# Reordering of operand splits and block products for the first two weight pairs of the MLP up projection

A Trainium2 kernel in Tile, reviewed for correctness before it was run.

## The reference

~~~python
import math
import jax
import jax.numpy as jnp
from jax import lax
import numpy as np
D_MODEL = 1024
BATCH = 1
SEQ = 1024
DEPTH = 1
HYENA_WIDTH = D_MODEL // 2
ATTN_WIDTH = D_MODEL - HYENA_WIDTH
ATTN_HEAD_DIM = 64
ATTN_HEADS = ATTN_WIDTH // (2 * ATTN_HEAD_DIM)
IN_WIDTH = 3 * HYENA_WIDTH + 3 * ATTN_WIDTH
FILTER_EMB_DIM = 33
FILTER_ORDER = 64
FILTER_TARGET = 1e-2
FILTER_FAST_DECAY_PCT = 0.3
FILTER_SLOW_DECAY_PCT = 1.5
D_FF = 4 * D_MODEL
ROPE_THETA = 10000.0
Q_BLOCK = 128
NORM_EPS = 1e-6
SUBLN_EPS = 1e-5
kernel_name = 'hybrid_hyena_diffattn_encoder_block'
F32 = jnp.float32
def rms_norm(x, gain, eps=NORM_EPS):
    xf = x.astype(F32)
    y = xf * lax.rsqrt(jnp.mean(xf * xf, axis=-1, keepdims=True) + eps)
    return (y * gain.astype(F32)).astype(x.dtype)
def short_conv_centred(u, w, b):
    L = u.shape[1]
    up = jnp.pad(u, ((0, 0), (1, 1), (0, 0)))
    return up[:, 0:L] * w[0] + up[:, 1:L + 1] * w[1] + up[:, 2:L + 2] * w[2] + b
def hyena_positional_features(L):
    bands = (FILTER_EMB_DIM - 1) // 2
    t = jnp.linspace(0.0, 1.0, L, dtype=F32)[:, None]
    w = (2.0 * math.pi / L) * jnp.arange(L, dtype=F32)[:, None]
    f = jnp.linspace(1e-4, bands - 1, bands, dtype=F32)[None, :]
    fw = f * w
    return jnp.concatenate([t, jnp.cos(fw), -jnp.sin(fw)], axis=-1)
def hyena_decay_window(L):
    t = jnp.linspace(0.0, 1.0, L, dtype=F32)[:, None]
    max_decay = math.log(FILTER_TARGET) / FILTER_FAST_DECAY_PCT
    min_decay = math.log(FILTER_TARGET) / FILTER_SLOW_DECAY_PCT
    deltas = jnp.linspace(min_decay, max_decay, HYENA_WIDTH, dtype=F32)[None, :]
    return jnp.exp(-t * jnp.abs(deltas))
def implicit_filters(z, decay, w1, b1, w2, b2, w3, b3, w4, freq):
    freq = freq.astype(F32)
    h = jnp.sin(freq * (z @ w1.astype(F32) + b1.astype(F32)))
    h = jnp.sin(freq * (h @ w2.astype(F32) + b2.astype(F32)))
    h = jnp.sin(freq * (h @ w3.astype(F32) + b3.astype(F32)))
    h = (h @ w4.astype(F32)).reshape(z.shape[0], 2, HYENA_WIDTH)
    h = h * decay[:, None, :]
    return h[:, 0], h[:, 1]
def fft_conv(u, h):
    L = u.shape[1]
    n = 2 * L
    uf = jnp.fft.rfft(u, n=n, axis=1)
    hf = jnp.fft.rfft(h, n=n, axis=0)
    return jnp.fft.irfft(uf * hf[None], n=n, axis=1)[:, :L]
def bidirectional_long_conv(u, h_fwd, h_bwd, bias):
    u32 = u.astype(F32)
    y_fwd = fft_conv(u32, h_fwd)
    y_bwd = jnp.flip(fft_conv(jnp.flip(u32, axis=1), h_bwd), axis=1)
    return y_fwd + y_bwd + u32 * bias.astype(F32)
def hyena_mixer(u, conv_w, conv_b, h_fwd, h_bwd, filt_bias):
    u = short_conv_centred(u, conv_w, conv_b)
    x0, x1, v = jnp.split(u, 3, axis=-1)
    y = bidirectional_long_conv(v * x1, h_fwd, h_bwd, filt_bias)
    return (y * x0.astype(F32)).astype(u.dtype)
def rope_tables(L):
    inv = ROPE_THETA ** (-jnp.arange(0, ATTN_HEAD_DIM, 2, dtype=F32) / ATTN_HEAD_DIM)
    ang = jnp.arange(L, dtype=F32)[:, None] * inv[None, :]
    ang = jnp.concatenate([ang, ang], axis=-1)
    return jnp.cos(ang), jnp.sin(ang)
def apply_rope(x, cos, sin):
    x = x.astype(F32)
    x1, x2 = jnp.split(x, 2, axis=-1)
    rot = jnp.concatenate([-x2, x1], axis=-1)
    return x * cos[None, :, None, None, :] + rot * sin[None, :, None, None, :]
def differential_attention(q, k, v, lam):
    B, S = q.shape[0], q.shape[1]
    nb = S // Q_BLOCK
    qb = q.reshape(B, nb, Q_BLOCK, ATTN_HEADS, 2, ATTN_HEAD_DIM).transpose(1, 0, 3, 4, 2, 5)
    kt = k.transpose(0, 2, 3, 1, 4)
    vt = v.astype(F32).transpose(0, 2, 1, 3)
    def block(q_blk):
        s = jnp.einsum('bhcqd,bhcsd->bhcqs', q_blk, kt)
        p = jax.nn.softmax(s, axis=-1)
        w = p[:, :, 0] - lam * p[:, :, 1]
        return jnp.einsum('bhqs,bhse->bhqe', w, vt)
    o = lax.map(block, qb)
    return o.transpose(1, 0, 3, 2, 4).reshape(B, S, ATTN_HEADS, 2 * ATTN_HEAD_DIM)
def setup_inputs(seed: int = 0) -> dict:
    key = jax.random.key(seed)
    ks = jax.random.split(key, 32)
    def nrm(k, shape, std):
        return std * jax.random.normal(k, shape, F32)
    def gain(k, n):
        return 1.0 + nrm(k, (DEPTH, n), 0.01)
    return {
        'x': jax.random.normal(ks[0], (BATCH, SEQ, D_MODEL), F32),
        'attn_pre_gain': gain(ks[1], D_MODEL),
        'attn_post_gain': gain(ks[2], D_MODEL),
        'w_in': nrm(ks[3], (DEPTH, D_MODEL, IN_WIDTH), D_MODEL ** -0.5),
        'conv_w': nrm(ks[4], (DEPTH, 3, 3 * HYENA_WIDTH), 3 ** -0.5),
        'conv_b': nrm(ks[5], (DEPTH, 3 * HYENA_WIDTH), 0.02),
        'filt_w1': nrm(ks[6], (DEPTH, FILTER_EMB_DIM, FILTER_ORDER), FILTER_EMB_DIM ** -0.5),
        'filt_b1': nrm(ks[7], (DEPTH, FILTER_ORDER), 0.1),
        'filt_w2': nrm(ks[8], (DEPTH, FILTER_ORDER, FILTER_ORDER), FILTER_ORDER ** -0.5),
        'filt_b2': nrm(ks[9], (DEPTH, FILTER_ORDER), 0.1),
        'filt_w3': nrm(ks[10], (DEPTH, FILTER_ORDER, FILTER_ORDER), FILTER_ORDER ** -0.5),
        'filt_b3': nrm(ks[11], (DEPTH, FILTER_ORDER), 0.1),
        'filt_w4': nrm(ks[12], (DEPTH, FILTER_ORDER, 2 * HYENA_WIDTH), 0.02),
        'filt_freq': 1.0 + nrm(ks[13], (DEPTH, FILTER_ORDER), 0.01),
        'filt_bias': nrm(ks[14], (DEPTH, HYENA_WIDTH), 1.0),
        'lam_q1': nrm(ks[15], (DEPTH, ATTN_HEAD_DIM), 0.1),
        'lam_k1': nrm(ks[16], (DEPTH, ATTN_HEAD_DIM), 0.1),
        'lam_q2': nrm(ks[17], (DEPTH, ATTN_HEAD_DIM), 0.1),
        'lam_k2': nrm(ks[18], (DEPTH, ATTN_HEAD_DIM), 0.1),
        'subln_gain': gain(ks[19], 2 * ATTN_HEAD_DIM),
        'w_out': nrm(ks[20], (DEPTH, HYENA_WIDTH + ATTN_WIDTH, D_MODEL), (HYENA_WIDTH + ATTN_WIDTH) ** -0.5),
        'mlp_pre_gain': gain(ks[21], D_MODEL),
        'mlp_post_gain': gain(ks[22], D_MODEL),
        'w_up': nrm(ks[23], (DEPTH, D_MODEL, D_FF), D_MODEL ** -0.5),
        'w_down': nrm(ks[24], (DEPTH, D_FF, D_MODEL), D_FF ** -0.5),
    }
def reference(x, attn_pre_gain, attn_post_gain, w_in, conv_w, conv_b, filt_w1, filt_b1, filt_w2, filt_b2,
              filt_w3, filt_b3, filt_w4, filt_freq, filt_bias, lam_q1, lam_k1, lam_q2, lam_k2, subln_gain,
              w_out, mlp_pre_gain, mlp_post_gain, w_up, w_down):
    B, S, _ = x.shape
    z = hyena_positional_features(S)
    decay = hyena_decay_window(S)
    cos, sin = rope_tables(S)
    scale = ATTN_HEAD_DIM ** -0.5
    for l in range(DEPTH):
        h = rms_norm(x, attn_pre_gain[l])
        proj = h @ w_in[l]
        u_hy = proj[..., :3 * HYENA_WIDTH]
        q, k, v = jnp.split(proj[..., 3 * HYENA_WIDTH:], 3, axis=-1)
        h_fwd, h_bwd = implicit_filters(z, decay, filt_w1[l], filt_b1[l], filt_w2[l], filt_b2[l],
                                        filt_w3[l], filt_b3[l], filt_w4[l], filt_freq[l])
        y_hy = hyena_mixer(u_hy, conv_w[l], conv_b[l], h_fwd, h_bwd, filt_bias[l])
        q = apply_rope(q.reshape(B, S, ATTN_HEADS, 2, ATTN_HEAD_DIM), cos, sin) * scale
        k = apply_rope(k.reshape(B, S, ATTN_HEADS, 2, ATTN_HEAD_DIM), cos, sin)
        v = v.reshape(B, S, ATTN_HEADS, 2 * ATTN_HEAD_DIM)
        lam_init = 0.8 - 0.6 * math.exp(-0.3 * l)
        lam = (jnp.exp(jnp.sum(lam_q1[l].astype(F32) * lam_k1[l].astype(F32)))
               - jnp.exp(jnp.sum(lam_q2[l].astype(F32) * lam_k2[l].astype(F32))) + lam_init)
        o = differential_attention(q, k, v, lam)
        o = rms_norm(o, subln_gain[l], SUBLN_EPS) * (1.0 - lam_init)
        y_attn = o.reshape(B, S, ATTN_WIDTH).astype(x.dtype)
        mix = jnp.concatenate([y_hy, y_attn], axis=-1) @ w_out[l]
        x = x + rms_norm(mix, attn_post_gain[l])
        h = rms_norm(x, mlp_pre_gain[l])
        y = jnp.square(jax.nn.relu(h @ w_up[l])) @ w_down[l]
        x = x + rms_norm(y, mlp_post_gain[l])
    return x
_first_inputs = setup_inputs
def setup_inputs(seed=0):
    import zlib
    import numpy as np
    out = dict(_first_inputs(seed))
    spreads = {}
    factors = {'attn_pre_gain': 10.722,
     'attn_post_gain': 38.949,
     'filt_freq': 8.0,
     'lam_k1': 21.609,
     'lam_k2': 37.626,
     'subln_gain': 64.0,
     'mlp_pre_gain': 52.516,
     'mlp_post_gain': 61.947,
     'conv_b': 5.595,
     'lam_q1': 5.043,
     'lam_q2': 3.303}
    for name, (base, spread) in spreads.items():
        noise = np.random.default_rng([zlib.crc32(name.encode()), seed]).standard_normal(out[name].shape)
        drawn = base * np.exp(spread * noise) if base else spread * noise
        out[name] = jnp.asarray(drawn.astype(out[name].dtype))
    for name, factor in factors.items():
        out[name] = (out[name] * factor).astype(out[name].dtype)
    return out
_narrow_inputs = setup_inputs
def setup_inputs(seed=0):
    out = dict(_narrow_inputs(seed))
    wider = {'attn_post_gain': 5.67,
     'lam_k2': 12.0,
     'subln_gain': 12.0,
     'mlp_pre_gain': 6.35,
     'mlp_post_gain': 7.49}
    for name, times in wider.items():
        mean = out[name].mean()
        out[name] = (mean + times * (out[name] - mean)).astype(out[name].dtype)
    return out
_drawn_inputs = setup_inputs
def setup_inputs(seed=0):
    import zlib
    import numpy as np
    out = dict(_drawn_inputs(seed))
    spreads = {}
    factors = {'lam_k2': 8.0, 'subln_gain': 8.0, 'conv_b': 2.673}
    for name, (base, spread) in spreads.items():
        noise = np.random.default_rng([zlib.crc32(name.encode()), seed]).standard_normal(out[name].shape)
        drawn = base * np.exp(spread * noise) if base else spread * noise
        out[name] = jnp.asarray(drawn.astype(out[name].dtype))
    for name, factor in factors.items():
        out[name] = (out[name] * factor).astype(out[name].dtype)
    return out
~~~

## The kernel before

This version deadlocked:

~~~text
DeadlockException: Deadlock detected!
Tile wS4_0_6221 (needed by I-6222, InstActivation from kernel.py::1145) is waiting for a slot of tag 'T' of pool 'S' (bufs=8); all of that tag's slots are held by h2T00_5270, h2T01_5271, h2T10_5272, h2T11_5273, h2T20_5274, h2T21_5275, xT2f0_6011, xT2f1_6012.
If the tiles on a line above must be live at the same time, raise bufs= for their tag or give some of them another tag.
  line 1448, in kernel: with tile.TileContext(nc, schedule_with_timeline_sim=True) as tc:
~~~

Parts that the change does not touch are left out, as marked.

~~~python
import math
import concourse.bass as bass
import concourse.tile as tile
from concourse import mybir
from concourse.masks import make_identity
from concourse._compat import with_exitstack
F32 = mybir.dt.float32
F32R = mybir.dt.float32r
I32 = mybir.dt.int32
AF = mybir.ActivationFunctionType
ALU = mybir.AluOpType
AX = mybir.AxisListType
PSUM = bass.MemoryType.PSUM
P = 128
D = 1024
L = 1024
KT = D // P
HW = 512
NH = 4
DH = 64
NF = 32
EPS = 1e-6
SUB_EPS = 1e-5
ORDER = (4, 8, "mlp", 5, 9, "s0", 6, 10, "s1", 7, 11)
LAG = 2
LAG2 = 4
CONV_LAG = 8.0
EHS = "PV"
EWG = ("VPPVVVVVV", "PPVVVVVVV")
EWU = ("V" * 9, "V" * 9)
EUV = "VPVPVPVV"
ELV = "PP"
EIV = "PPP"
EYC = "AP"
EWO = "PP"
EWL = "AV"
WL = 5
PSTEP = (11, 12, 15, 16, 19, 20, 23, 24)
VSTEP = (0, 1, 2, 3, 4, 5, 6, 7)
WSTEP = (25, 26, 27, 28, 29, 31, 32, 33)
NB = (1, 3)
LAGW = 2
SPL = (2, 1)
LDI = 3
STK = 3
TAIL = ((0, 0, (0, 1)), (1, 0, (2, 3)), (2, 0, (4, 5)), (3, 0, (6,)), (4, 1, (0, 1, 2, 3)), (5, 0, (7,)), (5, 1, (4, 5, 6, 7)))
LASTCUT = ((0, 512), (512, 256), (768, 256))
ET = mybir.EngineType
MAN = {ET.PE, ET.DVE, ET.Activation}
HALF = math.sqrt(0.5)
LAM_INIT = 0.8 - 0.6 * math.exp(0.0)
MAGIC = 12582912.0
PI_LO = 3.1415925
# ... lines 54 to 57 left out
def encoder_block(ctx, tc, a, out):
# ... lines 59 to 61 left out
    V = nc.vector
    G = nc.gpsimd
    cp = ctx.enter_context(tc.tile_pool(name="cp", bufs=1))
    sm = ctx.enter_context(tc.tile_pool(name="sm", bufs=4))
    S = ctx.enter_context(tc.tile_pool(name="S", bufs=1))
    ps = ctx.enter_context(tc.tile_pool(name="ps", bufs=1, space=PSUM))
    turn = [0]
    NBUF = {"A": 32, "B": 12, "W": 6, "T": 8, "U": 6}
    def slot(tag, shape, dt, name):
        return S.tile(shape, dt, tag=tag, bufs=NBUF[tag], name=name)
    def bank(name, tag=None):
# ... lines 73 to 75 left out
        return ps.tile([P, 512], F32, tag=tag, bufs=2 if tag == "t" else 1, name=name)
    def bank2(name):
        return ps.tile([P, 1024], F32, tag="b2", bufs=2, name=name)
    def f32(t):
        return t.bitcast(F32)
    def rsqrt(v, n, name):
        r = sm.tile([P, n], F32, tag=f"rs_r{n}", bufs=2, name=name + "_r")
        h = sm.tile([P, n], F32, tag=f"rs_h{n}", bufs=2, name=name + "_h")
        t = sm.tile([P, n], F32, tag=f"rs_t{n}", bufs=2, name=name + "_t")
# ... lines 85 to 96 left out
    def mean_rstd(ssq, n, name):
        v = sm.tile([P, n], F32, tag="rs_v", name=name + "_v")
        r = sm.tile([P, n], F32, tag="rs_r", name=name + "_r")
        t = sm.tile([P, n], F32, tag="rs_t", name=name + "_t")
# ... lines 101 to 117 left out
    eps_t = cp.tile([P, 1], F32, name="eps_t")
    V.memset(eps_t, EPS)
    warm = cp.tile([P, 1], F32, name="warm")
    act(out=warm, in_=eps_t, func=AF.Sqrt)
    ident = cp.tile([P, P], F32, name="ident")
    make_identity(nc, ident)
    ones = cp.tile([P, 1], F32, name="ones")
# ... lines 125 to 145 left out
    cols = cp.tile([P, 64], F32, name="cols")
    sub8 = cp.tile([P, 1], F32, name="sub8")
    gcols = cp.tile([P, 8], F32, name="gcols")
# ... lines 149 to 207 left out
    ssq = cp.tile([P, 8], F32, name="ssq")
# ... lines 209 to 286 left out
    SLOT = [((0, 2, 1, 3)[j % 4], j // 4) for j in range(8)]
# ... lines 288 to 290 left out
    RE, IM = slice(0, 256), slice(256, 512)
    ADD, SUB, MUL = ALU.add, ALU.subtract, ALU.mult
# ... lines 293 to 364 left out
    def filter_mlp():
# ... lines 366 to 394 left out
        ws = [cp.tile([P, 2, HW], F32R, tag=f"gb{s + 1}", name=f"ws{s}") for s in range(2)]
        rounded("A", ws[0], wsd)
        less("P", ws[1], wsd, ws[0])
        hs = [sm.tile([P, 512], F32R, tag="gr", bufs=2, name=f"h3{g}") for g in range(2)]
# ... lines 399 to 443 left out
    def conv_unit(hf, uv):
        c0, nm = hf * 256, f"u{hf}"
        bk, cp_ = {}, {}
        def fetch(j, copy=None):
# ... lines 448 to 450 left out
            if copy:
                cp_[j] = sm.tile([P, 512], F32, tag="gr", bufs=2, name=f"{copy}{j}{nm}")
# ... lines 453 to 594 left out
    rope = [cp.tile([P, L], F32, tag=f"gb{i + 1}", name=f"rope{i}") for i in range(2)]
# ... lines 596 to 722 left out
    def inverse_split(j, hf):
# ... lines 724 to 735 left out
        else:
            sm_, df_ = (IM, RE) if j == 1 else (RE, IM)
            sd = sm.tile([P, 512], F32, tag="gr", bufs=2, name=f"sd{j}{hf}")
# ... lines 739 to 773 left out
    lsum = cp.tile([P, 2], F32, name="lsum")
# ... lines 775 to 778 left out
    lexp = cp.tile([P, 2], F32, name="lexp")
    act(out=lexp, in_=lsum, func=AF.Exp)
    nlam = cp.tile([P, 1], F32, name="nlam")
# ... lines 782 to 796 left out
    def score(n):
        hd, qt = divmod(n, 8)
        nm = f"{hd}_{qt}"
        if qt == 0:
            soft[hd, "r0"] = sm.tile([P, 8], F32, tag="r0s", name=f"r0s{hd}")
        soft["m", n] = sm.tile([P, 2], F32, tag="nmax", name="nm" + nm)
        soft["r", n] = sm.tile([P, 2], F32, tag="r1", name="r1" + nm)
# ... lines 804 to 839 left out
    def values(n):
        h, i = divmod(n, 4)
        hd = h // 2
        if i == 0:
            soft["ov", h] = bank(f"o{h}", "o")
            if h % 2 == 0:
                soft["ss", hd] = sm.tile([P, 8], F32, tag="oss", name=f"oss{hd}")
# ... lines 847 to 859 left out
    def norm_scale(hd, hfs):
        n, c0 = 4 * len(hfs), 4 * hfs[0]
        v = sm.tile([P, n], F32, tag=f"rs_v{n}", bufs=2, name=f"vsl{hd}{c0}")
# ... lines 863 to 889 left out
    def out_weights(k, eng):
# ... lines 891 to 893 left out
        for h_ in range(2):
            sl = slice(h_ * 512, h_ * 512 + 512)
            raw = sm.tile([P, 512], F32, tag="gr", bufs=2, name=f"wo_raw{k}{h_}")
# ... lines 897 to 901 left out
    NQ = 8 * NH
# ... lines 903 to 1011 left out
    gb1 = cp.tile([P, D], F32, tag="gb1", name="gb1")
    nc.sync.dma_start(out=gb1, in_=a["attn_post_gain"].broadcast_to([P, D]))
    gb2 = cp.tile([P, D], F32, tag="gb2", name="gb2")
    nc.sync.dma_start(out=gb2, in_=a["mlp_pre_gain"].broadcast_to([P, D]))
    SINGLE = ("tt", "ox")
# ... lines 1017 to 1019 left out
    def post_load(i):
        xt = slot("T", [P, D], F32, f"xr{i}")
        nc.sync.dma_start(out=xt, in_=xv[i])
        res[i] = (xt, slot("B", [P, D], F32, f"mt{i}"), sm.tile([P, 2], F32, tag="sq", name=f"sq{i}"))
    def post_square(i):
        xt, t, sq = res[i]
        junk = sm.tile([P, D], mybir.dt.bfloat16, tag="gr", bufs=2, name=f"ms{i}")
# ... lines 1027 to 1050 left out
    XB = {}
    XF = {}
# ... lines 1053 to 1057 left out
    def norm2_split(i):
# ... lines 1059 to 1065 left out
            return
        if i == 4:
            XB["B11"] = [[h2T[k][s_] for k in range(4)] for s_ in range(2)]
            XB["B21"] = [[h2T[4 + k][s_] for k in range(4)] for s_ in range(2)]
            for nm in ("B22", "T1", "T3"):
                XF[nm] = x_tiles(nm + "f", F32)
        b12 = sm.tile([P, 512], F32, tag="gr", bufs=2, name=f"b12{i}")
        act(out=b12, in_=turned[i][0], func=AF.Copy)
        for k in range(4):
            act(out=XF["B22"][k][:, q], in_=turned[i][1][:, k * P:(k + 1) * P], func=AF.Copy)
        for k in range(4):
            V.tensor_tensor(out=XF["T1"][k][:, q], in0=turned[i][0][:, k * P:(k + 1) * P], in1=f32(h2T[k][0][:, q]), op=SUB)
        for k in range(4):
            V.tensor_tensor(out=XF["T3"][k][:, q], in0=turned[i][1][:, k * P:(k + 1) * P], in1=b12[:, k * P:(k + 1) * P], op=SUB)
        for k in range(4):
            V.tensor_tensor(out=XF["T1"][k][:, q], in0=XF["T1"][k][:, q], in1=f32(h2T[k][1][:, q]), op=SUB)
    def x_second():
        XF["T2"] = XF["T4"] = x_tiles2("T2f", "T", F32)
        for k in range(4):
            V.tensor_tensor(out=XF["T2"][k], in0=XF["B22"][k], in1=XF["T1"][k], op=SUB)
    def x_fourth():
        for s_, op in ((0, SUB), (1, ADD)):
            for k in range(4):
                x, y = f32(XB["B21"][s_][k]), XF["T2"][k]
                V.tensor_tensor(out=y, in0=(x, y)[s_], in1=(y, x)[s_], op=op)
    def x_split(nm):
        XB[nm] = [x_tiles(nm + "h"), x_tiles2(nm + "l", "B") if nm in ("T3", "T4") else x_tiles(nm + "l")]
        for k in range(4):
            act(out=XB[nm][0][k], in_=XF[nm][k], func=AF.Copy)
            less("V", XB[nm][1][k], XF[nm][k], XB[nm][0][k])
    NP = NF // 2
    EARLY = 4
    gd = [tc.dram_tile([P, L], F32, name=f"gu{f}") for f in range(NF)]
    XOF = {1: "B11", 2: "B21", 3: "B22", 4: "T4", 5: "T1", 6: "T2", 7: "T3"}
    WOF = {1: "A11", 2: "A12", 3: "S4", 4: "A22", 5: "S1", 6: "S2", 7: "S3"}
    WTAG = {"A11": "W", "A12": "W", "A22": "W", "S1": "B", "S2": "B", "S3": "B", "S4": "T"}
    wp, uraw, xb2, bx, gts, early = {}, {}, {}, {}, {}, {}
    def first_weights(p, tag, eng="P"):
        raw = col_raw(a["w_up"][0], 2 * p, f"wu{p}", tag)
        return raw
    def first_split(p, raw, tag, eng="P"):
        if tag == "A":
            for n, z in (("A11", 0), ("A12", 1)):
                hi, lo = (slot("A", [P, 4, P], F32R, f"wu{p}{n}{s_}") for s_ in range(2))
                act(out=hi, in_=raw[:, 4 * z:4 * z + 4, :], func=AF.Copy)
                less(eng, lo, raw[:, 4 * z:4 * z + 4, :], hi)
                wp[p, n] = hi, lo
            return
        hi, lo = col_split_as(raw, f"wu{p}", tag, [P, KT, P], eng)
        for n, z in (("A11", 0), ("A12", 1)):
            wp[p, n] = hi[:, 4 * z:4 * z + 4, :], lo[:, 4 * z:4 * z + 4, :]
    def up_raws(p):
        uraw[p] = []
        for z in range(2):
            raw = slot("U", [P, 4, 256], F32, f"wur{p}{z}")
            nc.sync.dma_start(out=raw, in_=a["w_up"][0].rearrange("(k p) n -> p k n", p=P)[:, 4 * z:4 * z + 4, p * 256:p * 256 + 256])
            uraw[p].append(raw)
    def block(p, n):
        return uraw[p][int(n[2]) - 1][:, :, (int(n[1]) - 1) * P:int(n[1]) * P]
    def piece(p, n):
        t = slot(WTAG[n], [P, 2, 4, P], F32R, f"w{n}_{p}")
        wp[p, n] = t[:, 0], t[:, 1]
        return t
    def direct(p, n, eng="V"):
        piece(p, n)
        hi, lo = wp[p, n]
        act(out=hi, in_=block(p, n), func=AF.Copy)
        less(eng, lo, block(p, n), hi)
    OVER = {"S1": "A22", "S3": "A21", "S2": "A11", "S4": "A12"}
    def sums(p, eng="V"):
        e = G if eng == "P" else V
        a11, a12, a21, a22 = (block(p, n) for n in ("A11", "A12", "A21", "A22"))
        e.tensor_tensor(out=a22, in0=a21, in1=a22, op=ADD)
        e.tensor_tensor(out=a21, in0=a11, in1=a21, op=SUB)
        e.tensor_tensor(out=a11, in0=a22, in1=a11, op=SUB)
        e.tensor_tensor(out=a12, in0=a12, in1=a11, op=SUB)
    def split(p, n, eng="V"):
        piece(p, n)
        hi, lo = wp[p, n]
        act(out=hi, in_=block(p, OVER[n]), func=AF.Copy)
        less(eng, lo, block(p, OVER[n]), hi)
    def product(p, m, out, start):
        w, x = wp[p, WOF[m]], XB[XOF[m]]
        for k in range(4):
            for n, (s_, o) in enumerate(((0, 0), (0, 1), (1, 0))):
                mm(out=out, lhsT=w[s_][:, k, :], rhs=x[o][k], start=(start and k == 0 and n == 0), stop=(k == 3 and n == 2))
    def squared(c):
        V.scalar_tensor_tensor(out=c, in0=c, scalar=0.0, in1=c, op0=ALU.max, op1=ALU.mult)
    def store(f, t, h=None):
        sl = slice(0, L) if h is None else slice(512 * h, 512 * h + 512)
        nc.gpsimd.dma_start(out=gd[f][:, sl], in_=t)
    def xbank(p):
        if p // 2 not in xb2:
            xb2[p // 2] = bank2(f"ux{p // 2}")
        return xb2[p // 2][:, 512 * (p % 2):512 * (p % 2) + 512]
    def rows1(p):
        if p not in gts:
            gts[p] = [slot("U", [P, 2, 512], F32, f"ga{p}"), None]
        return gts[p][0]
    def rows2(p):
        if gts[p][1] is None:
            gts[p][1] = cp.tile([P, 2, 512], F32, tag=f"gb{p % 2 + 1}", name=f"gb_{p}")
        return gts[p][1]
    def m1(p):
        product(p, 1, xbank(p), True)
        if p < EARLY:
            if p // 2 not in early:
                early[p // 2] = cp.tile([P, 2, 512], F32, tag=f"gb{p // 2 + 1}", name=f"gc{p // 2}")
            c = early[p // 2][:, p % 2, :]
        else:
            c = rows1(p)[:, 0, :]
        act(out=c, in_=xbank(p), func=AF.Copy)
    def m2(p):
        y = bank(f"uy{p}", "t")
        product(p, 2, y, True)
        c = early[p // 2][:, p % 2, :] if p < EARLY else rows1(p)[:, 0, :]
        V.tensor_tensor(out=c, in0=y, in1=c, op=ADD)
        squared(c)
        if p < EARLY:
            store(2 * p, c, 0)
    def m6(p):
        product(p, 6, xbank(p), False)
        act(out=rows1(p)[:, 1, :], in_=xbank(p), func=AF.Copy)
    def m5(p):
        bx[p] = bank(f"uz{p}", "ox"[p % 2])
        product(p, 5, bx[p], True)
    def m7(p):
        product(p, 7, xbank(p), False)
        c = rows2(p)[:, 1, :]
        act(out=c, in_=xbank(p), func=AF.Copy)
        V.tensor_tensor(out=c, in0=bx[p], in1=c, op=ADD)
        squared(c)
    def m4(p):
        product(p, 4, xbank(p), False)
        c = rows2(p)[:, 0, :]
        act(out=c, in_=xbank(p), func=AF.Relu)
        V.tensor_tensor(out=c, in0=xbank(p), in1=c, op=MUL)
        store(2 * p + 1, rows2(p).rearrange("p h n -> p (h n)"))
    def m3(p):
        product(p, 3, bx[p], False)
        c = rows1(p)[:, 1, :]
        V.tensor_tensor(out=c, in0=bx[p], in1=c, op=ADD)
        squared(c)
        if p < EARLY:
            store(2 * p, c, 1)
        else:
            store(2 * p, rows1(p).rearrange("p h n -> p (h n)"))
    with tc.manual_schedule(engines=MAN | {ET.Pool}):
        fr = {}
        for i in range(8):
            post_load(i)
            if i not in mixed:
                out_product(i, range(KT))
            if i == 4:
                fr[0] = first_weights(0, "B")
            if i == 6:
                fr[1] = first_weights(1, "B")
            if i == 7:
                for p in (2, 3):
                    fr[p] = first_weights(p, "W")
                up_raws(0)
            back = range(2) if i == 2 else (i - 1,) if i > 2 else ()
            for b in back:
                norm2_t(b)
            post_square(i)
            post_norm(i)
            for b in back:
                norm2_split(b)
            if i == 5:
                first_split(0, fr[0], "B")
            if i == 7:
                first_split(1, fr[1], "A")
        up_raws(1)
        m1(0)
        m2(0)
        first_split(2, fr[2], "W")
        m1(1)
        m2(1)
        norm2_t(7)
        norm2_split(7)
        first_split(3, fr[3], "W")
        x_second()
        x_split("T1")
        direct(0, "A22", "P")
        sums(0, "P")
        m1(2)
        split(0, "S1", "P")
        m2(2)
        x_split("T2")
        split(0, "S2", "P")
        m1(3)
        m2(3)
        split(0, "S3", "P")
        m5(0)
        x_split("T3")
        m6(0)
        m7(0)
        direct(1, "A22")
        sums(1)
        split(1, "S1")
        x_split("B22")
        m5(1)
        split(0, "S4")
        split(1, "S2")
        m3(0)
        x_fourth()
        x_split("T4")
        split(1, "S3")
        m6(1)
        up_raws(2)
        m4(0)
        split(1, "S4")
        direct(2, "A22")
        m7(1)
        sums(2)
        split(2, "S1")
        for p in (2, 3):
            split(p, "S2")
            m5(p)
            split(p, "S3")
            m4(p - 1)
            split(p, "S4")
            up_raws(p + 1)
            m6(p)
            if p == 3:
                direct(4, "A11")
                direct(4, "A12")
            m3(p - 1)
            direct(p + 1, "A22")
            sums(p + 1)
            m7(p)
            if p == 2:
                split(3, "S1")
        for p in range(EARLY, NP):
            more = p + 1 < NP
            if more:
                up_raws(p + 1)
            m1(p)
            split(p, "S2")
            if p < NP - 1:
                m4(p - 1)
                split(p, "S1")
                m2(p)
            else:
                split(p, "S1")
                m2(p)
                m4(p - 1)
            split(p, "S3")
            m3(p - 1)
            split(p, "S4")
            m6(p)
            if more:
                direct(p + 1, "A11")
            m5(p)
            if more:
                direct(p + 1, "A12")
            m7(p)
            if more:
                direct(p + 1, "A22")
                sums(p + 1)
        m3(NP - 1)
        m4(NP - 1)
    gb3 = cp.tile([P, D], F32, tag="gb1", name="gb3")
    nc.sync.dma_start(out=gb3, in_=a["mlp_post_gain"].broadcast_to([P, D]))
    yacc = [[slot("A", [P, 512], F32, f"ya{i}{mh}") for mh in range(2)] for i in range(8)]
    CF = 2
    NC = NF // CF
    gsp, downs = {}, {}
    def g_parts(f):
        raw = slot("W", [P, L], F32, f"gr{f}")
        nc.sync.dma_start(out=raw, in_=gd[f])
        hi, lo = gsp[f] = [slot("B", [P, L], F32R, f"g{f}{s_}") for s_ in range(2)]
        rounded("A", hi, raw)
        less("V", lo, raw, hi)
    def down_parts(f):
        raw = slot("W", [P, D], F32, f"wd_raw{f}")
        nc.sync.dma_start(out=raw, in_=a["w_down"][0, f * P:(f + 1) * P, :])
        hi, lo = downs[f] = [slot("T", [P, D], F32R, f"wd{f}{s_}") for s_ in range(2)]
        rounded("A", hi, raw)
        less("V", lo, raw, hi)
    for f in range(CF):
        down_parts(f)
        g_parts(f)
    for c in range(NC):
        for i in range(8):
            q0 = i * P
            last = c == NC - 1 and i == 7
            pd = [bank(f"dn{c}_{i}_{mh}", SINGLE[i % 2][mh]) for mh in range(2)]
            parts = LASTCUT if last else ((0, 512), (512, 512))
            order = [(ft, n, z) for ft in range(CF) for n in range(3) for z in range(len(parts))]
            if last:
                order.sort(key=lambda o_: o_[2])
            for ft, n, z in order:
                s_, o = ((0, 0), (0, 1), (1, 0))[n]
                m0, w = parts[z]
                mm(out=pd[m0 // 512][:, m0 % 512:m0 % 512 + w], lhsT=gsp[CF * c + ft][s_][:, q0:q0 + P], rhs=downs[CF * c + ft][o][:, m0:m0 + w],
                   start=(ft == 0 and n == 0), stop=(ft == CF - 1 and n == 2))
            if c == NC - 1:
                xt = slot("W", [P, D], F32, f"xo{i}")
                nc.sync.dma_start(out=xt, in_=x1_dram[i])
                t = slot("U", [P, D], F32, f"ot{i}")
                sq = sm.tile([P, 4], F32, tag="sq", name=f"so{i}")
                junk = sm.tile([P, D], mybir.dt.bfloat16, tag="gr", bufs=2, name=f"os_{i}")
            for z, (m0, w) in enumerate(parts):
                ys = yacc[i][m0 // 512][:, m0 % 512:m0 % 512 + w]
                pt = pd[m0 // 512][:, m0 % 512:m0 % 512 + w]
                if c == 0:
                    nc.scalar.copy(out=ys, in_=pt)
                else:
                    V.tensor_tensor(out=ys, in0=pt, in1=ys, op=ALU.add)
                if c == NC - 1:
                    act(out=junk[:, m0:m0 + w], in_=ys, func=AF.Square, accum_out=sq[:, z:z + 1])
                    eng = V if last and z == len(parts) - 1 else G
                    eng.tensor_tensor(out=t[:, m0:m0 + w], in0=ys, in1=gb3[:, m0:m0 + w], op=ALU.mult)
            if c == NC - 1:
                for z in range(1, len(parts)):
                    V.tensor_tensor(out=sq[:, z:z + 1], in0=sq[:, z - 1:z], in1=sq[:, z:z + 1], op=ALU.add)
                r = mean_rstd(sq[:, len(parts) - 1:len(parts)], 1, f"on{i}")
                for mh in range(2):
                    sl = slice(mh * 512, mh * 512 + 512)
                    V.scalar_tensor_tensor(out=xt[:, sl], in0=t[:, sl], scalar=r, in1=xt[:, sl], op0=ALU.mult, op1=ALU.add)
                    nc.sync.dma_start(out=ov[i][:, sl], in_=xt[:, sl])
            if c + 1 < NC and i % 2 == 1:
                (down_parts if i % 4 == 1 else g_parts)(CF * c + CF + i // 4)
def _round12(x):
    import numpy as np
    u = np.ascontiguousarray(x, np.float32).view(np.uint32).astype(np.uint64)
    u = (u + 0x7FF + ((u >> 12) & 1)) & ~np.uint64(0xFFF)
    return u.astype(np.uint32).view(np.float32)
def _constants():
    import numpy as np
    f4 = np.float32
    tau = (8 * np.arange(P)[None, :] + np.arange(8)[:, None]).reshape(-1)
    th = 2.0 * np.pi / 2048.0
    kk = np.arange(P)
    def parts(m):
        hi = _round12(m)
        return np.stack([hi, _round12(m - hi.astype(np.float64))])
    fwd = np.zeros((4, P, 2, 2, 2, P), f4)
    for j in range(8):
        ang = th * np.outer(8 * np.arange(P) + j, kk + 0.5)
        for cs, m in enumerate((np.cos(ang), np.sin(ang))):
            fwd[j // 2, :, j % 2, cs] = parts(m).transpose(1, 0, 2)
    inv = np.zeros((4, P, 2, 2, P), f4)
    for j in range(8):
        ang = th * np.outer(kk + 0.5, 8 * np.arange(P) + j)
        for cs, m in enumerate((np.cos(ang), np.sin(ang))):
            inv[j % 4, :, j // 4, cs] = m
    bands = 16
    t = np.linspace(0.0, 1.0, L, dtype=f4)[:, None]
    w = f4(2.0 * math.pi / L) * np.arange(L, dtype=f4)[:, None]
    f = np.linspace(1e-4, bands - 1, bands, dtype=f4)[None, :]
    fw = (f * w).astype(f4)
    z = np.concatenate([t, np.cos(fw), -np.sin(fw)], axis=-1).astype(f4)[tau]
    zt = np.zeros((P, 512), f4)
    zt[0:33] = z[0:512].T
    zt[64:97] = z[512:1024].T
    max_decay = math.log(1e-2) / 0.3
    min_decay = math.log(1e-2) / 1.5
    deltas = np.linspace(min_decay, max_decay, HW, dtype=f4)[None, :]
    dec = np.exp(-t * np.abs(deltas)).astype(f4)[tau].reshape(8, P, HW)
    invf = (f4(10000.0) ** (-np.arange(0, DH, 2, dtype=f4) / f4(DH))).astype(f4)
    ang = (np.arange(L, dtype=f4)[:, None] * invf[None, :]).astype(f4)[tau].T
    co, si = np.cos(ang), np.sin(ang)
    rope = np.stack([np.concatenate([co] * 4), np.concatenate([si] * 4)]).astype(f4)
    return {"c_fwd": fwd.reshape(4, P, 1024), "c_inv": inv.reshape(4, P, 512), "c_z": zt,
            "c_decay": dec, "c_rope": rope}
_INS = ["x", "attn_pre_gain", "attn_post_gain", "w_in", "conv_w", "conv_b", "filt_w1", "filt_b1", "filt_w2", "filt_b2",
        "filt_w3", "filt_b3", "filt_w4", "filt_freq", "filt_bias", "lam_q1", "lam_k1", "lam_q2", "lam_k2", "subln_gain",
        "w_out", "mlp_pre_gain", "mlp_post_gain", "w_up", "w_down"]
def kernel(**inputs):
    import numpy as np
    import concourse.bacc as bacc
    from concourse.bass_utils import run_bass_kernel_spmd
    nc = bacc.Bacc("TRN2", target_bir_lowering=False, num_devices=1)
    arrays, args = {}, {}
    host = {n: np.ascontiguousarray(inputs[n]) for n in _INS}
    host.update(_constants())
    for name, v in host.items():
        arrays[f"in_{name}_dram"] = v
        args[name] = nc.dram_tensor(f"in_{name}_dram", v.shape, mybir.dt.from_np(v.dtype), kind="ExternalInput").ap()
    out = nc.dram_tensor("out_0_dram", (1, L, D), F32, kind="ExternalOutput").ap()
    with tile.TileContext(nc, schedule_with_timeline_sim=True) as tc:
        encoder_block(tc, args, out)
    r = run_bass_kernel_spmd(nc, [arrays], core_ids=[0])
    return r.results[0]["out_0_dram"]
~~~

## The change

The up projection is a seven-product block multiplication whose operands are split into high and low float32r parts. The earlier order asked for the `S4` weights of pair 0, in tag `T`, while the float32 copy of `T2`/`T4` still filled the last two `T` slots. The new order forms and splits `T4` first, so those two slots are free before `split(0, "S4")`. The products follow suit: `m4(0)` and `m7(1)` run earlier, and `B22` is split just before `m3(0)` needs it.

~~~diff
--- before.py
+++ after.py
@@ -1262,22 +1262,22 @@
         m7(0)
         direct(1, "A22")
         sums(1)
         split(1, "S1")
+        x_fourth()
+        split(1, "S2")
+        m5(1)
+        x_split("T4")
+        m6(1)
+        split(1, "S3")
+        split(0, "S4")
+        m4(0)
         x_split("B22")
-        m5(1)
-        split(0, "S4")
-        split(1, "S2")
+        m7(1)
+        up_raws(2)
         m3(0)
-        x_fourth()
-        x_split("T4")
-        split(1, "S3")
-        m6(1)
-        up_raws(2)
-        m4(0)
         split(1, "S4")
         direct(2, "A22")
-        m7(1)
         sums(2)
         split(2, "S1")
         for p in (2, 3):
             split(p, "S2")
~~~

## The check

The check is the build for the chip, then a run in the instruction-level simulator with its race detector on. The run must end, and the outputs must be finite and agree with the reference within bounds. The ways it can end:

A. it passes
B. a data race: two accesses to the same memory (SBUF, PSUM or DRAM) that nothing orders, a PSUM bank conflict among them
C. a semaphore race: a wait that different increments can meet, or an increment or clear that is not ordered with a wait and can change what the wait sees
D. deadlock or hang: instructions wait on each other for ever, whether the build finds the cycle, the simulator stops, or the run times out
E. NaN or inf turns up in an output or on the way
F. wrong values: finite, but they differ from the reference by more than the check allows
G. a read of memory that was never written or still holds another tile's data, or an access out of bounds
H. the build refuses the kernel: no space, an operand or instruction that the hardware rules do not allow, or a check of the builder such as low-precision accumulation
I. the chip stops the program with an error

## The review, before the run

The section runs under `tc.manual_schedule(engines=MAN | {ET.Pool})`, so PE, DVE, ACT and Pool keep code order. The main risk is a tile whose slot is freed only by instructions queued behind it.

**Tag T (8 slots), the earlier deadlock.** Six slots hold `h2T` tiles, which `m1` and `m2` read for later pairs, and two hold `xT2f0/1`. Now `x_fourth()` and `x_split("T4")` precede `split(0, "S4")`. The last reads of `xT2f` are the copies and `less` of that split, so two slots become free for `wS4_0` and `wS4_1`. `wS4_2` waits for `m3(0)`, which comes earlier in code. This cycle is closed.

**Tag A (32 slots), least trusted.** The body of `x_tiles` is not shown. It takes no tag, and four-tile sets of `[P, 512]` fit only `A`. The final operand sets support this: T1 8, T2 8, T3h 4, B22 8 and T4h 4 make exactly 32, with `T3l` and `T4l` sent to `B`.

Live `A` tiles after `x_split("T3")`:
- T1 high and low: 8, read by every later `m5`.
- T2 high and low: 8, read by every later `m6`.
- T3 high: 4, read by every later `m7`.
- `XF["B22"]`: 4, still to be read by `x_split("B22")`.

That is 24. `T1f` and `T3f` are finished, and pair 1's `A11`/`A12` tiles ended with `m1(1)` and `m2(1)`.

In the old order the B22 split came next. It peaked at 29 and ended at 28, and T4h then made 32. In the new order T4h comes first, making 28 with four slots free. The B22 loop then runs `act(out=XB[nm][0][k], ...)` and `less("V", XB[nm][1][k], XF[nm][k], XB[nm][0][k])`:
- k=0: two slots taken, then `B22f0` released; 29 held.
- k=1: peak 31, then 30.
- k=2: peak 32, then 31.
- k=3: B22h3 takes slot 32. B22l3 needs a 33rd.

`B22f3` cannot be released before B22l3 is written, because the same `less` reads it. The other 31 tiles all have later readers. On PE, `m7(1)` is followed by `m3(0)`, which needs all of B22, and the `m5(2)`, `m6(2)` and later products sit behind it. So PE can free none of the slots. If ACT takes all four high tiles first, the low tiles have none at all, so no interleaving helps. Converting B22 now needs one slot more than the tag has.

**Tag B (12).** `wS2_1`, T4l (2) and `wS3_1` join T3l (2), the remaining `h2T` tiles and `wS1_1`. Pair 0's S1 to S3 end at `m5(0)`, `m6(0)` and `m7(0)`, all earlier. No shortage shows.

**Tag U (6).** Pairs 0 and 1 of raws (4) plus `rows1(0)` and `rows1(1)` make 6. `up_raws(2)` follows `split(0, "S4")`, the last reader of pair 0's raws. Safe.

**Tag W and gb1/gb2.** `A22` of pairs 0 and 1 fits. `rows2(0)` follows the stores of `early[0]`; `rows2(1)` on `gb2` follows those of `early[1]`. Safe.

**PSUM.** Pair 1's bank still sees m1, m6, m7, m4 in order, and pair 0 sees m4 after m7. `bx[0]` and `bx[1]` use different tags; `m3(0)` still follows `m7(0)`. Groups sharing `b2` are in separate 2 KiB banks. The first matmul of each bank has `start=True`, and the accumulation without `start` matches the Trainium skill's "PSUM — Partial Sum Buffer" page.

**Data order and numerics.** `x_fourth` overwrites T2f after `x_split("T2")` has read it. It yields B21 − T2, as before. The in-place `sums` and `OVER` blocks are read after they are formed. Tile supplies the cross-engine waits. No value changes.

The likely report comes at build time: a B22 low tile waiting for a slot of `A`, whose 32 slots are held by T1, T2, T3h, T4h, B22h, the earlier B22l tiles and `B22f3`.

Chances: A 7%, B 1%, C 1%, D 87%, E 0.5%, F 1.5%, G 0.5%, H 1%, I 0.5%.

Forecast: D.

## The result

The version deadlocked.

~~~text
DeadlockException: Deadlock detected!
Tile wur31_6368 (needed by I-6369, InstDMACopy from kernel.py::1121) is waiting for a slot of tag 'U' of pool 'S' (bufs=6); all of that tag's slots are held by ga0_6164, ga1_6242, wur11_5913, wur20_6297, wur21_6299, wur30_6366.
Tile xB22l3_6272 (needed by I-6280, InstTensorTensor from kernel.py::117) is waiting for a slot of tag 'A' of pool 'S' (bufs=32); all of that tag's slots are held by xB22f3_5652, xB22h0_6265, xB22h1_6266, xB22h2_6267, xB22h3_6268, xB22l0_6269, xB22l1_6270, xB22l2_6271, xT1h0_6017, xT1h1_6018, xT1h2_6019, xT1h3_6020, xT1l0_6021, xT1l1_6022, xT1l2_6023, xT1l3_6024, xT2h0_6074, xT2h1_6075, xT2h2_6076, xT2h3_6077, xT2l0_6078, xT2l1_6079, xT2l2_6080, xT2l3_6081, xT3h0_6138, xT3h1_6139, xT3h2_6140, xT3h3_6141, xT4h0_6216, xT4h1_6217, xT4h2_6218, xT4h3_6219.
If the tiles on a line above must be live at the same time, raise bufs= for their tag or give some of them another tag.
  line 1448, in kernel: with tile.TileContext(nc, schedule_with_timeline_sim=True) as tc:
~~~

## The repair

A later version passed the same check. Against the failing version:

~~~diff
--- before.py
+++ after.py
@@ -1138,77 +1138,78 @@
         e.tensor_tensor(out=a22, in0=a21, in1=a22, op=ADD)
         e.tensor_tensor(out=a21, in0=a11, in1=a21, op=SUB)
         e.tensor_tensor(out=a11, in0=a22, in1=a11, op=SUB)
         e.tensor_tensor(out=a12, in0=a12, in1=a11, op=SUB)
     def split(p, n, eng="V"):
         piece(p, n)
         hi, lo = wp[p, n]
         act(out=hi, in_=block(p, OVER[n]), func=AF.Copy)
         less(eng, lo, block(p, OVER[n]), hi)
-    def product(p, m, out, start):
+    def product(p, m, out):
         w, x = wp[p, WOF[m]], XB[XOF[m]]
         for k in range(4):
             for n, (s_, o) in enumerate(((0, 0), (0, 1), (1, 0))):
-                mm(out=out, lhsT=w[s_][:, k, :], rhs=x[o][k], start=(start and k == 0 and n == 0), stop=(k == 3 and n == 2))
+                mm(out=out, lhsT=w[s_][:, k, :], rhs=x[o][k],
+                   start=(m in (1, 2, 5) and k == 0 and n == 0), stop=(k == 3 and n == 2), skip_group_check=m in (3, 4, 6, 7))
     def squared(c):
         V.scalar_tensor_tensor(out=c, in0=c, scalar=0.0, in1=c, op0=ALU.max, op1=ALU.mult)
     def store(f, t, h=None):
         sl = slice(0, L) if h is None else slice(512 * h, 512 * h + 512)
         nc.gpsimd.dma_start(out=gd[f][:, sl], in_=t)
     def xbank(p):
         if p // 2 not in xb2:
             xb2[p // 2] = bank2(f"ux{p // 2}")
         return xb2[p // 2][:, 512 * (p % 2):512 * (p % 2) + 512]
     def rows1(p):
         if p not in gts:
             gts[p] = [slot("U", [P, 2, 512], F32, f"ga{p}"), None]
         return gts[p][0]
     def rows2(p):
         if gts[p][1] is None:
             gts[p][1] = cp.tile([P, 2, 512], F32, tag=f"gb{p % 2 + 1}", name=f"gb_{p}")
         return gts[p][1]
     def m1(p):
-        product(p, 1, xbank(p), True)
+        product(p, 1, xbank(p))
         if p < EARLY:
             if p // 2 not in early:
                 early[p // 2] = cp.tile([P, 2, 512], F32, tag=f"gb{p // 2 + 1}", name=f"gc{p // 2}")
             c = early[p // 2][:, p % 2, :]
         else:
             c = rows1(p)[:, 0, :]
         act(out=c, in_=xbank(p), func=AF.Copy)
     def m2(p):
         y = bank(f"uy{p}", "t")
-        product(p, 2, y, True)
+        product(p, 2, y)
         c = early[p // 2][:, p % 2, :] if p < EARLY else rows1(p)[:, 0, :]
         V.tensor_tensor(out=c, in0=y, in1=c, op=ADD)
         squared(c)
         if p < EARLY:
             store(2 * p, c, 0)
     def m6(p):
-        product(p, 6, xbank(p), False)
+        product(p, 6, xbank(p))
         act(out=rows1(p)[:, 1, :], in_=xbank(p), func=AF.Copy)
     def m5(p):
         bx[p] = bank(f"uz{p}", "ox"[p % 2])
-        product(p, 5, bx[p], True)
+        product(p, 5, bx[p])
     def m7(p):
-        product(p, 7, xbank(p), False)
+        product(p, 7, xbank(p))
         c = rows2(p)[:, 1, :]
         act(out=c, in_=xbank(p), func=AF.Copy)
         V.tensor_tensor(out=c, in0=bx[p], in1=c, op=ADD)
         squared(c)
     def m4(p):
-        product(p, 4, xbank(p), False)
+        product(p, 4, xbank(p))
         c = rows2(p)[:, 0, :]
         act(out=c, in_=xbank(p), func=AF.Relu)
         V.tensor_tensor(out=c, in0=xbank(p), in1=c, op=MUL)
         store(2 * p + 1, rows2(p).rearrange("p h n -> p (h n)"))
     def m3(p):
-        product(p, 3, bx[p], False)
+        product(p, 3, bx[p])
         c = rows1(p)[:, 1, :]
         V.tensor_tensor(out=c, in0=bx[p], in1=c, op=ADD)
         squared(c)
         if p < EARLY:
             store(2 * p, c, 1)
         else:
             store(2 * p, rows1(p).rearrange("p h n -> p (h n)"))
     with tc.manual_schedule(engines=MAN | {ET.Pool}):
         fr = {}
@@ -1260,24 +1261,24 @@
         x_split("T3")
         m6(0)
         m7(0)
         direct(1, "A22")
         sums(1)
         split(1, "S1")
         x_fourth()
         split(1, "S2")
         m5(1)
+        x_split("B22")
+        m6(1)
         x_split("T4")
-        m6(1)
         split(1, "S3")
         split(0, "S4")
         m4(0)
-        x_split("B22")
         m7(1)
         up_raws(2)
         m3(0)
         split(1, "S4")
         direct(2, "A22")
         sums(2)
         split(2, "S1")
         for p in (2, 3):
             split(p, "S2")
~~~

## Which parts matter

Each of these was run through the same check:

- the repair without its part at lines 1269 to 1274 (from `x_split("T4")`) of the failing version: deadlocked, as before

## Why

The fault is the order of the two operand splits in the rewritten stretch. `x_split("T4")` stands before `m6(1)`, and `x_split("B22")` stands after `m4(0)`. Both fill tag `A` of pool `S`, which has 32 slots, and only one of them gives any back.

**Slots of A when `x_split("T4")` starts.** Twenty-four are held:
- T1 high and low: 8
- T2 high and low: 8
- T3 high: 4 (its low half is in `B`)
- the float32 tiles `xB22f0` to `xB22f3`: 4

T4's source lies in tag `T` and its low half in `B`, so its split takes four `A` slots and frees none. That makes 28. B22's split takes eight `A` slots and frees its four source tiles one by one. Each source is released only after `less("V", XB[nm][1][k], XF[nm][k], XB[nm][0][k])` has read it. Starting from 28, the occupancy after k=0, 1 and 2 is 29, 30 and 31. At k=3 `xB22h3` takes slot 32, and `xB22l3` would be the 33rd tile.

**The message agrees tile by tile.** The holders are T1 8, T2 8, T3h 4, T4h 4, B22h 4, `xB22l0` to `xB22l2` and `xB22f3`, which is 32.

**The cycle in code order.** The holders T1, T2, T3h and T4h are written first. Then the `less` for `xB22l3` waits. After it come `m7(1)`, `m3(0)` and the remaining products of pairs 1 and up. `xB22f3` is freed only by the waiting `less` itself. B22's other tiles are needed by `m3(0)`, which also needs `xB22l3`. T1, T2, T3h and T4h are read again by `m5`, `m6`, `m7` and `m4` of later pairs, which stand behind `m3(0)` on PE under `tc.manual_schedule`. Nothing ahead of the waiter can free a slot.

**The U line follows from this.** `wur31` is the second tile of `up_raws(3)`, called in the trip `p == 2`. Its holder `wur11` contains `A12` of pair 1, last read by `split(1, "S4")`. Its holder `ga0` is finished and stored by `m3(0)`. Both stand behind the stuck `less`. The repair leaves the size of `U` alone, and that line is gone.

**What the repair does.** It moves `x_split("B22")` to directly after `m5(1)` and puts `x_split("T4")` after `m6(1)`. B22 now starts from 24, peaks at 29 and ends at 28, and T4h then fills exactly 32. T4 is still split before `split(0, "S4")`, so `xT2f0` and `xT2f1` leave tag `T` in time. That keeps the cure for the earlier deadlock over `T`. This removes the cycle; it does not silence the check. The run of the repair without this reordering deadlocked as before, so this repair does not work without the reordering.

**The other part of the repair.** `product` now derives `start` from `m in (1, 2, 5)`. The callers passed `True` for exactly those products before, so the flag's values are unchanged. `skip_group_check` for products 3, 4, 6 and 7 is new. By its name it passes over a check; the run that kept it and left out the reordering still deadlocked.

**Not settled.** The reordering without the `product` edits was not run, so it is open whether a later stage would have objected without `skip_group_check`. Raising the `bufs` of `A` instead was not run either.

## On a chip

Nothing shown puts this fault on a chip: the exception is raised at build time from the `TileContext` line, so no program results. By the code the shortage is real, since 33 tiles with reads still to come want 32 slots, and giving `xB22l3` any held slot but that of `xB22f3`, which the same `less` reads, would overwrite an operand still to be read.

## The review in hindsight

The review was right in letter and in cause. The deciding step was to count tag `A` through each trip of the B22 loop rather than only before and after it: "k=3: B22h3 takes slot 32. B22l3 needs a 33rd." It then closed the cycle by noting that `xB22f3` is read by the same `less`, and that `m3(0)` on PE blocks the last readers of the other tiles.

The body of `x_tiles` is not printed. The review inferred tag `A` from the totals of the final operand sets, and the holder list confirms the inference.

It did not foresee the line of the report for tag `U`, which is printed first. Its check of `U` stopped at `up_raws(2)`, which was indeed satisfied. `up_raws(3)` stalls only because `split(1, "S4")` and `m3(0)` are stuck behind the B22 split, so the forecast does not suffer.

## What to carry to other kernels

When a reorder frees slots of one tag, recount every other tag that the moved steps touch, at each trip and not only at the ends. Of two steps that fill the same tag, one that releases its own source tiles there needs room for its peak, so it may fit only before a step that releases nothing. Where a deadlock report names several tags, find which waiter stands first in code order; the others may only be queued behind it.
